# Sample stage: the Vector engine's per-step order, with the two copies of finished attention outputs out of PSUM placed elsewhere in the step

A Trainium2 kernel in raw Bass, reviewed for correctness before it was run.

## The reference

~~~python
import jax, jax.numpy as jnp
from jax import lax
import numpy as np
D_MODEL = 1024
BATCH = 1
SEQ = 1024
DEPTH = 1
DEC_BATCH = 8
DEC_SEQ = 8
PAST_LEN = 4096
PAGE_SIZE = 128
HEAD_DIM = 64
DILATED_GROUPS = ((128, 1), (512, 4), (2048, 16))
N_GROUPS = 3
H_A = 4
H_B = 4
D_A = N_GROUPS * H_A * HEAD_DIM
D_A_OUT = H_A * HEAD_DIM
D_B = H_B * HEAD_DIM
D_FF = 2816
CONV_W = 3
ROPE_THETA = 10000.0
EPS = 1e-6
Q_BLOCK = 128
SB_BIAS_INIT = -8.0
D_IN = 3 * D_A + 3 * D_B + 2 * D_MODEL
SPLITS = (D_A, 2 * D_A, 3 * D_A, 3 * D_A + D_B, 3 * D_A + 2 * D_B, 3 * D_A + 3 * D_B)
kernel_name = "hybrid_dilated_stickbreak_decoder_step"
def rmsnorm(x, g):
    xf = x.astype(jnp.float32)
    y = xf * lax.rsqrt(jnp.mean(xf * xf, axis=-1, keepdims=True) + EPS)
    return (y * g.astype(jnp.float32)).astype(x.dtype)
def rope(x, pos):
    half = HEAD_DIM // 2
    inv = ROPE_THETA ** (-jnp.arange(half, dtype=jnp.float32) / half)
    ang = pos.astype(jnp.float32)[:, None] * inv[None, :]
    cos = jnp.cos(ang)[:, None, :]
    sin = jnp.sin(ang)[:, None, :]
    xf = x.astype(jnp.float32)
    x1, x2 = xf[..., :half], xf[..., half:]
    return jnp.concatenate([x1 * cos - x2 * sin, x2 * cos + x1 * sin], axis=-1).astype(x.dtype)
def in_projection(x, pos, norm_g, w_in, b_gate):
    B, S, _ = x.shape
    h = rmsnorm(x, norm_g)
    z = h @ w_in
    qa, ka, va, qb, kb, vb, g = jnp.split(z, SPLITS, axis=-1)
    heads_a = (B, S, N_GROUPS * H_A, HEAD_DIM)
    qa = rope(qa.reshape(heads_a), pos).reshape(B, S, N_GROUPS, H_A, HEAD_DIM)
    ka = rope(ka.reshape(heads_a), pos).reshape(B, S, N_GROUPS, H_A, HEAD_DIM)
    va = va.reshape(B, S, N_GROUPS, H_A, HEAD_DIM)
    heads_b = (B, S, H_B, HEAD_DIM)
    qb, kb, vb = qb.reshape(heads_b), kb.reshape(heads_b), vb.reshape(heads_b)
    gate = jax.nn.sigmoid(g + b_gate).reshape(B, S, 2, D_MODEL)
    return qa, ka, va, qb, kb, vb, gate
def dilated_block(q, q_idx, k, v, window, dilation):
    n_keys = window // dilation + 1
    offs = jnp.arange(n_keys, dtype=jnp.int32) * dilation
    idx = q_idx[:, None] - offs[None, :]
    valid = idx >= 0
    idx_c = jnp.maximum(idx, 0)
    kg = k[:, idx_c]
    vg = v[:, idx_c]
    s = jnp.einsum('bqhd,bqjhd->bhqj', q, kg).astype(jnp.float32) * (HEAD_DIM ** -0.5)
    s = jnp.where(valid[None, None], s, -jnp.inf)
    lse = jax.nn.logsumexp(s, axis=-1)
    p = jnp.exp(s - lse[..., None])
    o = jnp.einsum('bhqj,bqjhd->bqhd', p.astype(v.dtype), vg)
    return o, lse.transpose(0, 2, 1)
def dilated_mixture(q, groups):
    outs, lses = [], []
    for g, (window, dilation) in enumerate(DILATED_GROUPS):
        k, v, q_idx = groups[g]
        o, lse = dilated_block(q[:, :, g], q_idx, k, v, window, dilation)
        outs.append(o)
        lses.append(lse)
    w = jax.nn.softmax(jnp.stack(lses, axis=0), axis=0)
    o = jnp.einsum('gbqh,gbqhd->bqhd', w.astype(outs[0].dtype), jnp.stack(outs, axis=0))
    B, Q = q.shape[:2]
    return o.reshape(B, Q, D_A_OUT)
def stick_breaking_block(q, q_pos, k, v, k_pos, sb_bias):
    z = jnp.einsum('bqhd,blhd->bhql', q, k).astype(jnp.float32) * (HEAD_DIM ** -0.5)
    z = z + sb_bias.astype(jnp.float32)[None, :, None, None]
    mask = (k_pos[None, :] < q_pos[:, None])[None, None]
    log_1m = jnp.where(mask, jax.nn.log_sigmoid(-z), 0.0)
    suffix = lax.cumsum(log_1m, axis=3, reverse=True) - log_1m
    a = jnp.where(mask, jnp.exp(jax.nn.log_sigmoid(z) + suffix), 0.0)
    o = jnp.einsum('bhql,blhd->bqhd', a.astype(v.dtype), v)
    B, Q = q.shape[:2]
    return o.reshape(B, Q, D_B)
def conv_ffn(h, conv_buf, w_up, conv_w, conv_b, w_down):
    u = h @ w_up
    u_ext = jnp.concatenate([conv_buf.astype(u.dtype), u], axis=1)
    S = u.shape[1]
    c = conv_b + conv_w[0] * u_ext[:, 0:S]
    for i in range(1, CONV_W):
        c = c + conv_w[i] * u_ext[:, i:i + S]
    a, b = jnp.split(c, 2, axis=-1)
    return (jax.nn.gelu(a) * b) @ w_down, u_ext[:, -(CONV_W - 1):]
def finish_block(x, o_a, o_b, gate, conv_buf, lw):
    (norm1_g, w_in, b_gate, w_proj_a, w_proj_b, w_o, norm2_g, w_up, conv_w, conv_b, w_down,
     sb_bias) = lw
    m = gate[:, :, 0] * (o_a @ w_proj_a) + gate[:, :, 1] * (o_b @ w_proj_b)
    x = x + m @ w_o
    f, new_conv = conv_ffn(rmsnorm(x, norm2_g), conv_buf, w_up, conv_w, conv_b, w_down)
    return x + f, new_conv
def prompt_layer(x, lw):
    B, S, _ = x.shape
    sb_bias = lw[11]
    pos = jnp.arange(S, dtype=jnp.int32)
    qa, ka, va, qb, kb, vb, gate = in_projection(x, pos, lw[0], lw[1], lw[2])
    nb = S // Q_BLOCK
    pos_blocks = pos.reshape(nb, Q_BLOCK)
    qa_blocks = qa.reshape(B, nb, Q_BLOCK, N_GROUPS, H_A, HEAD_DIM).transpose(1, 0, 2, 3, 4, 5)
    qb_blocks = qb.reshape(B, nb, Q_BLOCK, H_B, HEAD_DIM).transpose(1, 0, 2, 3, 4)
    def a_body(args):
        q_blk, q_idx = args
        return dilated_mixture(q_blk, [(ka[:, :, g], va[:, :, g], q_idx) for g in range(N_GROUPS)])
    def b_body(args):
        q_blk, q_pos = args
        return stick_breaking_block(q_blk, q_pos, kb, vb, pos, sb_bias)
    o_a = lax.map(a_body, (qa_blocks, pos_blocks)).transpose(1, 0, 2, 3).reshape(B, S, D_A_OUT)
    o_b = lax.map(b_body, (qb_blocks, pos_blocks)).transpose(1, 0, 2, 3).reshape(B, S, D_B)
    conv0 = jnp.zeros((B, CONV_W - 1, 2 * D_FF), x.dtype)
    y, new_conv = finish_block(x, o_a, o_b, gate, conv0, lw)
    kv_a = jnp.stack([ka, va], axis=3)
    new_kva = [kv_a[:, S - min(w, S):, g] for g, (w, _) in enumerate(DILATED_GROUPS)]
    new_kvb = jnp.stack([kb, vb], axis=2)
    return y, new_kva, new_kvb, new_conv
def sample_layer(x, kva_bufs, kvb_pool, page_table, conv_buf, lw):
    B, Sd, _ = x.shape
    sb_bias = lw[11]
    past_len = page_table.shape[1] * PAGE_SIZE
    pos = past_len + jnp.arange(Sd, dtype=jnp.int32)
    qa, ka, va, qb, kb, vb, gate = in_projection(x, pos, lw[0], lw[1], lw[2])
    groups, new_kva = [], []
    for g in range(N_GROUPS):
        buf = kva_bufs[g]
        lg = buf.shape[1]
        new_rows = jnp.stack([ka[:, :, g], va[:, :, g]], axis=2)
        full = jnp.concatenate([buf.astype(new_rows.dtype), new_rows], axis=1)
        groups.append((full[:, :, 0], full[:, :, 1], lg + jnp.arange(Sd, dtype=jnp.int32)))
        new_kva.append(full[:, -lg:])
    o_a = dilated_mixture(qa, groups)
    past = kvb_pool[page_table].reshape(B, past_len, 2, H_B, HEAD_DIM)
    new_kvb = jnp.stack([kb, vb], axis=2)
    full_b = jnp.concatenate([past.astype(new_kvb.dtype), new_kvb], axis=1)
    k_pos = jnp.arange(past_len + Sd, dtype=jnp.int32)
    o_b = stick_breaking_block(qb, pos, full_b[:, :, 0], full_b[:, :, 1], k_pos, sb_bias)
    y, new_conv = finish_block(x, o_a, o_b, gate, conv_buf, lw)
    return y, new_kva, new_kvb, new_conv
def setup_inputs(seed: int = 0) -> dict:
    key = jax.random.key(seed)
    ks = jax.random.split(key, 24)
    f32 = jnp.float32
    def nrm(k, shape, scale):
        return jax.random.normal(k, shape, f32) * scale
    n_pages = PAST_LEN // PAGE_SIZE
    n_used = DEC_BATCH * n_pages
    n_pool = n_used + max(1, n_used // 4)
    perm = jax.random.permutation(ks[0], n_pool)
    page_table = perm[:n_used].reshape(DEC_BATCH, n_pages).astype(jnp.int32)
    win = [min(w, PAST_LEN) for (w, _) in DILATED_GROUPS]
    return {
        "x_prompt": nrm(ks[1], (BATCH, SEQ, D_MODEL), 1.0),
        "x_sample": nrm(ks[2], (DEC_BATCH, DEC_SEQ, D_MODEL), 1.0),
        "cache_kva1": nrm(ks[3], (DEPTH, DEC_BATCH, win[0], 2, H_A, HEAD_DIM), 1.0),
        "cache_kva2": nrm(ks[4], (DEPTH, DEC_BATCH, win[1], 2, H_A, HEAD_DIM), 1.0),
        "cache_kva3": nrm(ks[5], (DEPTH, DEC_BATCH, win[2], 2, H_A, HEAD_DIM), 1.0),
        "cache_kvb": nrm(ks[6], (DEPTH, n_pool, PAGE_SIZE, 2, H_B, HEAD_DIM), 1.0),
        "cache_conv": nrm(ks[7], (DEPTH, DEC_BATCH, CONV_W - 1, 2 * D_FF), 1.0),
        "page_table": page_table,
        "norm1_g": 1.0 + nrm(ks[8], (DEPTH, D_MODEL), 0.02),
        "w_in": nrm(ks[9], (DEPTH, D_MODEL, D_IN), D_MODEL ** -0.5),
        "b_gate": nrm(ks[10], (DEPTH, 2 * D_MODEL), 0.02),
        "w_proj_a": nrm(ks[11], (DEPTH, D_A_OUT, D_MODEL), D_A_OUT ** -0.5),
        "w_proj_b": nrm(ks[12], (DEPTH, D_B, D_MODEL), D_B ** -0.5),
        "w_o": nrm(ks[13], (DEPTH, D_MODEL, D_MODEL), D_MODEL ** -0.5),
        "norm2_g": 1.0 + nrm(ks[14], (DEPTH, D_MODEL), 0.02),
        "w_up": nrm(ks[15], (DEPTH, D_MODEL, 2 * D_FF), D_MODEL ** -0.5),
        "conv_w": nrm(ks[16], (DEPTH, CONV_W, 2 * D_FF), CONV_W ** -0.5),
        "conv_b": nrm(ks[17], (DEPTH, 2 * D_FF), 0.02),
        "w_down": nrm(ks[18], (DEPTH, D_FF, D_MODEL), D_FF ** -0.5),
        "sb_bias": SB_BIAS_INIT + nrm(ks[20], (DEPTH, H_B), 0.1),
        "norm_f_g": 1.0 + nrm(ks[19], (D_MODEL,), 0.02),
    }
def reference(x_prompt, x_sample, cache_kva1, cache_kva2, cache_kva3, cache_kvb, cache_conv,
              page_table, norm1_g, w_in, b_gate, w_proj_a, w_proj_b, w_o, norm2_g, w_up,
              conv_w, conv_b, w_down, sb_bias, norm_f_g):
    xp, xs = x_prompt, x_sample
    p_kva1, p_kva2, p_kva3, p_kvb, p_conv = [], [], [], [], []
    s_kva1, s_kva2, s_kva3, s_kvb, s_conv = [], [], [], [], []
    for i in range(DEPTH):
        lw = (norm1_g[i], w_in[i], b_gate[i], w_proj_a[i], w_proj_b[i], w_o[i], norm2_g[i],
              w_up[i], conv_w[i], conv_b[i], w_down[i], sb_bias[i])
        xp, kva_p, kvb_p, conv_p = prompt_layer(xp, lw)
        xs, kva_s, kvb_s, conv_s = sample_layer(
            xs, [cache_kva1[i], cache_kva2[i], cache_kva3[i]], cache_kvb[i], page_table,
            cache_conv[i], lw)
        p_kva1.append(kva_p[0]); p_kva2.append(kva_p[1]); p_kva3.append(kva_p[2])
        p_kvb.append(kvb_p); p_conv.append(conv_p)
        s_kva1.append(kva_s[0]); s_kva2.append(kva_s[1]); s_kva3.append(kva_s[2])
        s_kvb.append(kvb_s); s_conv.append(conv_s)
    y_prompt = rmsnorm(xp, norm_f_g)
    y_sample = rmsnorm(xs, norm_f_g)
    return (y_prompt, y_sample,
            jnp.stack(p_kva1), jnp.stack(p_kva2), jnp.stack(p_kva3), jnp.stack(p_kvb), jnp.stack(p_conv),
            jnp.stack(s_kva1), jnp.stack(s_kva2), jnp.stack(s_kva3), jnp.stack(s_kvb), jnp.stack(s_conv))
_drawn_inputs = setup_inputs
def setup_inputs(seed=0):
    import zlib
    import numpy as np
    out = dict(_drawn_inputs(seed))
    spreads = {}
    factors = {'cache_kvb': 25.984,
     'norm1_g': 2.986,
     'b_gate': 8.0,
     'w_proj_b': 26.384,
     'norm2_g': 2.781,
     'conv_b': 3.682,
     'sb_bias': 64.0,
     'norm_f_g': 8.059}
    for name, (base, spread) in spreads.items():
        noise = np.random.default_rng([zlib.crc32(name.encode()), seed]).standard_normal(out[name].shape)
        drawn = base * np.exp(spread * noise) if base else spread * noise
        out[name] = __import__('jax').numpy.asarray(drawn.astype(out[name].dtype))
    for name, factor in factors.items():
        out[name] = (out[name] * factor).astype(out[name].dtype)
    return out
~~~

## The kernel before

This version passed the check below.

Parts that the change does not touch are left out, as marked.

~~~python
from contextlib import ExitStack, contextmanager
import concourse.bass as bass
import numpy as np
from concourse import mybir
F32 = mybir.dt.float32
F32R = mybir.dt.float32r
I32 = mybir.dt.int32
ALU = mybir.AluOpType
ACT = mybir.ActivationFunctionType
AX = mybir.AxisListType
ds = bass.ds
P = 128
D = 1024
KD = D // P
SEQ = 1024
QT = SEQ // P
NB = 8
NS = 8
SROWS = NB * NS
ROWS = SEQ + SROWS
RT = QT + 1
HD = 64
PAST = 4096
PAGE = 128
PAGES = PAST // PAGE
NPOOL = 320
FF = 2816
FT = FF // P
ZC = 3072
WCH = 512
QA, KA, VA, QB, KB, VB = 0, 768, 1536, 2304, 2560, 2816
EPS = 1e-6
SQRT = "sqrt_and_others"
SLOTS = 4
Z_MAX = 41.0
SCALE = HD ** -0.5
BIG = -1e30
EXP_LN = "natural_log_exp_and_others"
WINDOWS = (128, 512, 2048)
DILATIONS = (1, 4, 16)
CHUNK = 364
ROWCHUNKS = ((0, CHUNK), (CHUNK, 2 * CHUNK), (2 * CHUNK, ROWS))
FRONT = 2 * CHUNK
KH, SIDE = KD // 2, ROWS // 2
PLAIN_UP = 3
UNITS = FT - PLAIN_UP
FH = FT // 2
# ... lines 48 to 53 left out
def shape_constants():
    pos = np.concatenate([np.arange(SEQ), *[np.tile(PAST + np.arange(NS), NB)] * 2]).astype(np.float32)
# ... lines 56 to 94 left out
class Store:
    def __init__(self, nc, ctx, stage):
        self.nc, self.ctx, self.stage, self.sems = nc, ctx, stage, []
    def sb(self, name, shape, dt=F32):
        return self.ctx.enter_context(self.nc.sbuf_tensor(f"{self.stage}_{name}", shape, dt))
    def psum(self, name, cols):
        return self.ctx.enter_context(self.nc.psum_tensor(f"{self.stage}_{name}", [P, cols], F32))
    def sem(self, name):
        self.sems.append(self.nc.alloc_semaphore(f"{self.stage}_{name}"))
# ... lines 104 to 119 left out
SLOT_OF = {"S1": 0, "A22": 1, "S4": 2, "A11": 4, "A12": 5, "S2": 6, "S3": 7}
USER_OF = {"A11": "P1", "A12": "P2", "S4": "P3", "A22": "P4", "S1": "P5", "S2": "P6", "S3": "P7"}
SUM_OF = {"S3": 1, "S2": 2, "S1": 3, "S4": 4}
# ... lines 123 to 129 left out
def front_stage(nc, K, a, o, hT_hi, hT_lo, zs, gs, td, copied):
    with stage(nc, "fr") as s:
        w_in, b_gate = a["w_in"], a["b_gate"]
        XS, WS = 3, 3
        words = lambda *shape: [P, *shape]
        def shared(*sets):
            got, most = [], max(sum(int(np.prod(shape[1:])) for _, shape, _ in tiles) for tiles in sets)
            for tiles in sets:
                with ExitStack() as ctx:
                    for name, shape, dt in tiles:
                        got.append(ctx.enter_context(nc.sbuf_tensor(f"fr_{name}", shape, dt)))
# ... lines 141 to 186 left out
        NZ, NU = 6, D // P
        ROPED = (2, 3, 4)
        LASTZ = NZ - 1
# ... lines 190 to 192 left out
        HC = WCH // 2
# ... lines 194 to 802 left out
def prompt_dilated_stage(nc, K, a, zs, ls, oTd):
    with stage(nc, "pd") as s:
# ... lines 805 to 808 left out
        UNITS = [(g, t) for g in range(3) for t in range(QT)]
        H, N = len(UNITS), 2 * len(UNITS)
# ... lines 811 to 827 left out
        LAG = H // 2
        LOADS = [(0, 0), (0, 1), (1, None), (2, None)]
# ... lines 830 to 1071 left out
def prompt_stick_stage(nc, K, G, a, zs, oTd, extra_pool):
    with stage(nc, "ps") as s:
# ... lines 1074 to 1094 left out
        ORDER = (0, 1, 4, 6, 7, 5, 3, 2)
        TURN_NEW, SCORE_NEW, SUM_NEW = 2, 4, 6
        PAIRS = [(qt, hp) for qt in ORDER for hp in range(2)]
        new_tiles = [range(max(ORDER[:u], default=-1) + 1, qt + 1) for u, qt in enumerate(ORDER)]
        LONG = max(p for p, (qt, _) in enumerate(PAIRS) if qt >= QT // 2)
        N = len(PAIRS)
# ... lines 1101 to 1169 left out
        def _(act):
# ... lines 1171 to 1180 left out
            def take_odds(n):
                L = length(n // 2)
                act.wait_ge(z_done, 2 * wave_after(n // 2) + n % 2 - 1)
                act.activation(odds[:, n % 8, 0:L], odds[:, n % 8, 0:L], ACT.Exp, scale=SCALE).then_inc(odds_done, 1)
            def soften(n):
                L = length(n // 2)
# ... lines 1187 to 1190 left out
            def leave(n):
                L = length(n // 2)
# ... lines 1193 to 1235 left out
        def _(dve):
# ... lines 1237 to 1292 left out
            def scan(n):
                L = length(n // 2)
# ... lines 1295 to 1298 left out
            def weigh(n):
                L = length(n // 2)
# ... lines 1301 to 1483 left out
def sample_stage(nc, K, G, a, zs, oTd, early):
    with stage(nc, "sm") as s:
        C = 4 * NS
        HALF = PAGES // 2
        STICK = 2 * NB
        STEPS = STICK + NB
# ... lines 1490 to 1512 left out
        near_done, o_done, x_ready, x_done = (s.sem(n) for n in ("near_done", "o_done", "x_ready", "x_done"))
        wp_hi_done, o_hi_done, samples_hi_done, split_done = (s.sem(n) for n in ("wp_hi_done", "o_hi_done", "samples_hi_done", "split_done"))
        block = s.ctx.enter_context(nc.Block())
        def is_stick(k):
            return k % 3 < 2
        def stick(k):
            return k // 3 * 2 + k % 3
        def landed(k, g):
            return sum(64 if is_stick(i) else 16 for i in range(k % SLOTS, k + 1, SLOTS))
        def page(k, i):
            return page_group(G, k, i // 4)[:, i % 4, :]
        @block.sync
        def _(sp):
            sp.dma_start(fold[:, :], a["fold"]).then_inc(small_in, 16)
            sp.dma_start(after[:, :], a["after"]).then_inc(small_in, 16)
            sp.dma_start(same[:, :], a["every"]).then_inc(small_in, 16)
            sp.dma_start(mask[:, :], a["maskd"]).then_inc(small_in, 16)
            load_pages(sp, G, a, (0, 1), 3, 4)
            for g in range(3):
                sp.dma_start(vnew[C + g * NS:C + (g + 1) * NS, :, :],
                             zs[SEQ:ROWS, VA + g * 256:VA + g * 256 + 256].rearrange("(b i) c -> i b c", i=NS)).then_inc(vnew_in, 16)
            load_pages(sp, G, a, (0, 1), 4, STEPS, v_done)
            sp.wait_ge(v_done, STEPS - 2)
            sp.wait_ge(K["dilated_stored"], 32)
            sp.wait_ge(G["o_stored"], 16)
            for half, (w, part_in) in enumerate(((a["w_proj_a"], early["first_in"]), (a["w_proj_b"], early["rest_in"]))):
                for q in range(2 * half, 2 * half + 2):
                    sp.dma_start(early["wp_raw"][:, q, :], w[q % 2 * P:q % 2 * P + P, :]).then_inc(part_in, 16)
                for q in range(2 * half, 2 * half + 2):
                    sp.dma_start(early["oT"][:, q, 0:SEQ], oTd[:, q, :]).then_inc(part_in, 16)
            sp.wait_ge(early["first_in"], 64)
            sp.wait_ge(early["rest_in"], 64)
        @block.gpsimd
        def _(pool):
            load_pages(pool, G, a, (2, 3), 3, STEPS, v_done)
        def move(eng, k, e):
            u, bank = e % 2, e % 4 * 512
            n = 512 if is_stick(k) or e < 6 else P
            eng.wait_ge(turned, k * 8 + e - 7)
            eng.wait_ge(z_ready, k)
            dst, src = kt[:, u, e // 2, 0:n], tbank[:, bank:bank + n]
            if u == 0:
                eng.activation(dst, src, ACT.Copy).then_inc(moved[0], 1)
            else:
                eng.tensor_copy(dst, src).then_inc(moved[1], 1)
        @block.scalar
        def _(act):
            act.preload_act_table_set(EXP_LN)
            for k in range(STEPS):
                u, more = k % 2, k + 1 < STEPS
                if is_stick(k):
                    m = stick(k)
                    v = m % 2
                    act.wait_ge(z_done, k + 1)
                    act.activation(odds[:, u, :], odds[:, u, :], ACT.Exp, scale=SCALE).then_inc(odds_done, 1)
                    act.wait_ge(odds_done, m + 1)
                    if m >= 2:
                        act.wait_ge(scanned, m - 1)
                    act.activation(soft[:, v, :], odds[:, u, :], ACT.Ln, bias=1.0).then_inc(soft_done, 1)
                    if more:
                        move(act, k + 1, 0)
                    act.wait_ge(scanned, m + 1)
                    if m >= 2:
                        act.wait_ge(a_done, k - 2)
                    act.activation(left[:, v, :], suffix[:, v, :], ACT.Exp, scale=-1.0).then_inc(left_done, 1)
                    if more:
                        move(act, k + 1, 2)
                        move(act, k + 1, 4)
                        move(act, k + 1, 6)
                    act.wait_ge(nbias_done, m + 1)
                    if k >= 2:
                        act.wait_ge(o_done, k - 1)
                    act.activation(factor[:, u:u + 1], nbias[:, v:v + 1], ACT.Exp).then_inc(factor_done, 1)
                else:
                    b = k // 3
                    w = b % 2
                    act.wait_ge(nm_done, b + 1)
                    if b >= 2:
                        act.wait_ge(share_done, b - 1)
                    act.activation(odds[:, u, :], odds[:, u, :], ACT.Exp, bias=nm[:, w:w + 1], scale=SCALE,
                                   accum_out=den[:, w:w + 1]).then_inc(a_done, 1)
                    if more:
                        for e in range(0, 8, 2):
                            move(act, k + 1, e)
                    act.wait_ge(peak_done, b + 1)
                    act.wait_ge(o_done, k - 1)
                    act.activation(factor[:, u:u + 1], peak[:, w:w + 1], ACT.Exp).then_inc(factor_done, 1)
            act.wait_ge(early["first_in"], 64)
            for q in range(2):
                act.activation(early["wp_hi"][:, q, :], early["wp_raw"][:, q, :], ACT.Copy).then_inc(wp_hi_done, 1)
            for q in range(2):
                act.activation(early["o_hi"][:, q, 0:SEQ], early["oT"][:, q, 0:SEQ], ACT.Copy).then_inc(o_hi_done, 1)
            act.preload_act_table_set(SQRT)
            act.wait_ge(early["rest_in"], 64)
            for q in range(2, 4):
                act.activation(early["wp_hi"][:, q, :], early["wp_raw"][:, q, :], ACT.Copy).then_inc(wp_hi_done, 1)
            act.wait_ge(x_done, 4 * (2 * NB - 1))
            act.activation(early["oT"][:, 2:4, SEQ:ROWS], oT[:, :, :], ACT.Copy).then_inc(split_done, 1)
            act.wait_ge(x_done, 4 * 2 * NB)
            act.activation(early["o_hi"][:, :, SEQ:ROWS], oT_a[:, :, :], ACT.Copy).then_inc(samples_hi_done, 1)
        @block.vector
        def _(dve):
            def exponents(k):
                u = k % 2
                dve.wait_ge(z_ready, k + 1)
                if k >= 2:
                    dve.wait_ge(a_turned, k - 1)
                dve.tensor_scalar(odds[:, u, :], zbank[:, u * 512:u * 512 + 512], bias_z[:, :], Z_MAX / SCALE,
                                  ALU.add, ALU.min).then_inc(z_done, 1)
            def suffix_sums(k):
                m, v = stick(k), stick(k) % 2
                dve.wait_ge(soft_done, m + 1)
                if m >= 2:
                    dve.wait_ge(carry_ready, m)
                    dve.wait_ge(left_done, m - 1)
                dve.tensor_tensor_scan(out=suffix[:, v, ::-1], data0=soft[:, v, ::-1],
                                       data1=K["ones"][:, 0:1].to_broadcast([P, 512]), initial=0.0,
                                       op0=ALU.add, op1=ALU.mult).then_inc(scanned, 1)
            def weights(k):
                u, m = k % 2, stick(k)
                dve.wait_ge(left_done, m + 1)
                dve.tensor_tensor(odds[:, u, :], odds[:, u, :], left[:, m % 2, :], ALU.mult).then_inc(a_done, 1)
            def carried(k):
                m, v = stick(k), stick(k) % 2
                dve.wait_ge(carry_ready, m + 1)
                if m >= 2:
                    dve.wait_ge(factor_done, k - 2)
                dve.scalar_tensor_tensor(out=nbias[:, v:v + 1], in0=carry_sum, scalar=-1.0,
                                         in1=total[:, m // 2:m // 2 + 1], op0=ALU.mult, op1=ALU.subtract).then_inc(nbias_done, 1)
            def maxima(k):
                u, b = k % 2, k // 3
                w = b % 2
                dve.wait_ge(z_ready, k + 1)
                dve.wait_ge(a_turned, k - 1)
                if b >= 2:
                    dve.wait_ge(peak_done, b - 1)
                    dve.wait_ge(mx_turned, b - 1)
                    dve.wait_ge(a_done, k - 5)
                dve.tensor_tensor_reduce(out=odds[:, u, :], in0=zbank[:, u * 512:u * 512 + 512], in1=mask[:, :], scale=1.0,
                                         scalar=-3e38, op0=ALU.add, op1=ALU.max, accum_out=mx[:, w:w + 1]).then_inc(z_done, 1)
                dve.wait_ge(z_done, k + 1)
                dve.tensor_scalar(nm[:, w:w + 1], mx[:, w:w + 1], -SCALE, None, ALU.mult).then_inc(nm_done, 1)
            def tops(k):
                b = k // 3
                dve.wait_ge(mx_turned, b + 1)
                dve.tensor_reduce(top[:, :], maxima_row.rearrange("p (g c) -> p c g", g=4), AX.X, ALU.max).then_inc(top_found, 1)
                dve.wait_ge(top_found, b + 1)
                if b >= 2:
                    dve.wait_ge(top_spread, b - 1)
                dve.tensor_copy(tops4[:, b % 2, :, :], top[:, :].unsqueeze(1).to_broadcast([1, 4, C])).then_inc(top_done, 1)
            def peaks(k):
                b = k // 3
                w = b % 2
                dve.wait_ge(top_spread, b + 1)
                dve.wait_ge(nm_done, b + 1)
                if b >= 2:
                    dve.wait_ge(factor_done, k - 5)
                dve.scalar_tensor_tensor(out=peak[:, w:w + 1], in0=top_sum, scalar=-SCALE, in1=nm[:, w:w + 1],
                                         op0=ALU.mult, op1=ALU.subtract).then_inc(peak_done, 1)
            def move_weights(k):
                u = k % 2
                dve.wait_ge(a_turned, k + 1)
                if k >= 2:
                    dve.wait_ge(v_done, k - 1)
                dve.tensor_copy(awT[:, u, :, :].rearrange("p j c -> p (j c)"), abank[:, :]).then_inc(a_moved, 1)
            def read_out(k):
                u, b = k % 2, k // 3
                w = b % 2
                dve.wait_ge(v_done, k + 1)
                dve.wait_ge(factor_done, k + 1)
                if b:
                    dve.wait_ge(x_ready, 2 * b - 1 if k % 3 == 0 else 2 * b)
                if not is_stick(k):
                    dve.wait_ge(a_done, k + 1)
                    dve.tensor_tensor(share[:, w:w + 1], den[:, w:w + 1], factor[:, u:u + 1], ALU.mult).then_inc(share_done, 1)
                dve.tensor_scalar(out[:, k % 3, :], obank[:, 0:256], factor[:, u:u + 1], None,
                                  ALU.mult).then_inc(o_done, 1)
            def place(b):
                dve.wait_ge(x_ready, 2 * b + 1)
                for hp in range(2):
                    for h in range(2):
                        part, c = slice(h * HD, h * HD + HD), hp * C + (2 * hp + h) * NS
                        dve.tensor_copy(oT[part, hp, b * NS:b * NS + NS], xbank[part, c:c + NS]).then_inc(x_done, 1)
            def place_shared(b):
                dve.wait_ge(x_ready, 2 * b + 2)
                dve.reciprocal(parts[:, :], xbank[:, 2 * C:3 * C]).then_inc(least_done, 1)
                dve.wait_ge(least_done, b + 1)
                for hp in range(2):
                    for h in range(2):
                        part, c = slice(h * HD, h * HD + HD), (2 * hp + h) * NS
                        dve.tensor_tensor(oT_a[part, hp, b * NS:b * NS + NS], xbank[part, hp * C + c:hp * C + c + NS],
                                          parts[part, c:c + NS], ALU.mult).then_inc(x_done, 1)
            for k in range(STEPS):
                more = k + 1 < STEPS
                if is_stick(k):
                    exponents(k)
                    suffix_sums(k)
                    if more:
                        move(dve, k + 1, 1)
                    weights(k)
                    if k >= 4 and k % 3 == 1:
                        place(k // 3 - 1)
                    if more:
                        move(dve, k + 1, 3)
                    if k:
                        read_out(k - 1)
                    if more:
                        move(dve, k + 1, 5)
                        move(dve, k + 1, 7)
                    carried(k)
                    move_weights(k)
                else:
                    maxima(k)
                    if more:
                        move(dve, k + 1, 1)
                    read_out(k - 1)
                    if more:
                        move(dve, k + 1, 3)
                    if k >= 5:
                        place_shared(k // 3 - 1)
                    if more:
                        move(dve, k + 1, 5)
                        move(dve, k + 1, 7)
                    tops(k)
                    move_weights(k)
                    peaks(k)
            def rest_wp(q):
                dve.wait_ge(wp_hi_done, q + 1)
                dve.tensor_tensor(early["wp_lo"][:, q, :], early["wp_raw"][:, q, :], early["wp_hi"][:, q, :].bitcast(F32),
                                  ALU.subtract).then_inc(split_done, 1)
            def rest_o(q):
                dve.wait_ge(o_hi_done, q + 1)
                dve.tensor_tensor(early["o_lo"][:, q, 0:SEQ], early["oT"][:, q, 0:SEQ], early["o_hi"][:, q, 0:SEQ].bitcast(F32),
                                  ALU.subtract).then_inc(split_done, 1)
            dve.wait_ge(early["first_in"], 64)
            rest_wp(0)
            rest_wp(1)
            rest_o(0)
            place(NB - 1)
            read_out(STEPS - 1)
            rest_o(1)
            place_shared(NB - 1)
            dve.wait_ge(samples_hi_done, 1)
            dve.tensor_tensor(early["o_lo"][:, 0:2, SEQ:ROWS], oT_a[:, :, :], early["o_hi"][:, :, SEQ:ROWS].bitcast(F32),
                              ALU.subtract).then_inc(split_done, 1)
            dve.wait_ge(split_done, 6)
        @block.tensor
        def _(pe):
            def turn(k):
                for e in range(8):
                    g, hp = e // 2, e % 2
                    i = (k - 1) * 8 + e
                    if hp == 0:
                        pe.wait_ge(G["page_in"][k % SLOTS][g], landed(k, g))
                    if i >= 4:
                        pe.wait_ge(moved[hp], i // 2 - 1)
                    for j in range(4 if is_stick(k) or g < 3 else 1):
                        last = pe.transpose(tbank[:, e % 4 * 512 + j * P:e % 4 * 512 + j * P + P],
                                            page(k, 4 * g + j)[:, hp * P:hp * P + P], K["ident"][:, :])
                    last.then_inc(turned, 1)
            def scores(k):
                for hp in range(2):
                    if k:
                        pe.wait_ge(moved[hp], 4 * k)
                if k >= 2:
                    pe.wait_ge(z_done, k - 1)
                z0, b = k % 2 * 512, k // 3
                if is_stick(k):
                    for hp in range(2):
                        if hp == 1 and k % 3 == 0 and k:
                            spread_tops(k - 1)
                        for g in range(4):
                            last = pe.matmul(zbank[C * g:C * g + C, z0:z0 + 512], qpad[:, 6 + hp, b, :],
                                             kt[:, hp, g, :], start=(hp == 0), stop=(hp == 1), tile_position=(0, C * g))
                else:
                    for hp in range(2):
                        for j in range(4):
                            pe.matmul(zbank[C * j:C * j + C, z0:z0 + P], qpad[:, 2 + hp, b, :], kt[:, hp, 0, j * P:j * P + P],
                                      start=(hp == 0), stop=False, tile_position=(0, C * j), skip_group_check=True)
                        for j in range(4):
                            pe.matmul(zbank[C * j:C * j + C, z0 + P:z0 + 3 * P], qpad[:, 4 + hp, b, :],
                                      kt[:, hp, 1 + j // 2, j % 2 * 2 * P:j % 2 * 2 * P + 2 * P],
                                      start=False, stop=False, tile_position=(0, C * j), skip_group_check=True)
                        for j in range(4):
                            pe.matmul(zbank[C * j:C * j + C, z0 + 3 * P:z0 + 4 * P], qpad[:, hp, b, :], kt[:, hp, 3, 0:P],
                                      start=False, stop=(hp == 1), tile_position=(0, C * j), skip_group_check=True)
                    for g in range(3):
                        for hp in range(2):
                            c = z0 + 3 * P + C + g * NS
                            last = pe.matmul(zbank[0:C, c:c + NS], qpad[:, 2 * g + hp, b, :],
                                             new_kT[:, 2 * g + hp, b * NS:b * NS + NS], start=(hp == 0), stop=(hp == 1),
                                             tile_position=(0, 0), skip_group_check=True)
                last.then_inc(z_ready, 1)
            def carry(k):
                m = stick(k)
                pe.wait_ge(scanned, m + 1)
                if k:
                    pe.wait_ge(o_done, k)
                late = m % 2 == 0
                last = pe.matmul(carry_sum, after[:, :], suffix[:, m % 2, 0:1], start=True, stop=late)
                if not late:
                    last = pe.matmul(carry_sum, same[:, :], suffix[:, (m - 1) % 2, 0:1], start=False, stop=True)
                last.then_inc(carry_ready, 1)
            def turn_maxima(k):
                b = k // 3
                pe.wait_ge(z_done, k + 1)
                pe.wait_ge(o_done, k)
                if b:
                    pe.wait_ge(x_done, 4 * 2 * b)
                pe.transpose(maxima_row, mx[:, b % 2:b % 2 + 1], K["ident"][:, :]).then_inc(mx_turned, 1)
            def spread_tops(k):
                b = k // 3
                pe.wait_ge(top_done, b + 1)
                pe.matmul(top_sum, tops4[:, b % 2, :, :].rearrange("p g c -> p (g c)"), K["ones"][0:1, 0:1],
                          start=True, stop=True).then_inc(top_spread, 1)
            def turn_weights(k):
                pe.wait_ge(a_done, k + 1)
                if k:
                    pe.wait_ge(a_moved, k)
                for j in range(4):
                    last = pe.transpose(abank[:, j * P:j * P + P], odds[:, k % 2, j * P:j * P + P], K["ident"][:, :])
                last.then_inc(a_turned, 1)
            def values(k):
                u = k % 2
                if k:
                    pe.wait_ge(o_done, k)
                pe.wait_ge(a_moved, k + 1)
                if is_stick(k):
                    pe.wait_ge(nbias_done, stick(k) + 1)
                else:
                    pe.wait_ge(peak_done, k // 3 + 1)
                def add(g, w, v, first, final, row=0):
                    return pe.matmul(obank[C * g:C * g + C, 0:256], w, v, start=first, stop=final,
                                     tile_position=(row, C * g), skip_group_check=True)
                if is_stick(k):
                    for j in range(4):
                        for g in range(4):
                            last = add(g, awT[:, u, j, C * g:C * g + C], page(k, 4 * g + j)[:, 256:512], j == 0, j == 3)
                else:
                    b = k // 3
                    if b == 0:
                        pe.wait_ge(vnew_in, 48)
                    for j, at in enumerate((lambda g: g, lambda g: 4 + 2 * g, lambda g: 5 + 2 * g)):
                        for g in range(4):
                            add(g, awT[:, u, j, C * g:C * g + C], page(k, at(g))[:, 256:512], j == 0, False)
                    for g in range(4):
                        part = slice(C * g, C * g + C)
                        last = add(g, awT[part, u, 3, part], page(k, 12)[part, 256:512], False, g > 0, C * g)
                        if g == 0:
                            last.then_inc(near_done, 1)
                    pe.wait_ge(near_done, b + 1)
                    last = add(0, awT[C:C + 3 * NS, u, 3, 0:C], vnew[C:C + 3 * NS, b, :], False, True, C)
                last.then_inc(v_done, 1)
            def turn_out(b):
                pe.wait_ge(o_done, 3 * b + 2)
                if b:
                    pe.wait_ge(x_done, 4 * 2 * b)
                for hp in range(2):
                    x = xbank[:, hp * C:hp * C + C]
                    pe.matmul(x, new_v[:, hp * P:hp * P + P], new_aw[:, b, :], start=True, stop=False)
                    for u in range(2):
                        last = pe.matmul(x, out[:, u, hp * P:hp * P + P], fold[:, :], start=False, stop=(u == 1))
                last.then_inc(x_ready, 1)
            def turn_out_shared(b):
                pe.wait_ge(o_done, 3 * b + 3)
                pe.wait_ge(x_done, 4 * (2 * b + 1))
                for hp in range(2):
                    pe.matmul(xbank[:, hp * C:hp * C + C], out[:, 2, hp * P:hp * P + P], fold[:, :], start=True, stop=True)
                pe.matmul(xbank[:, 2 * C:3 * C], share[:, b % 2:b % 2 + 1].to_broadcast([P, P]), fold[:, :],
                          start=True, stop=True).then_inc(x_ready, 1)
            scores(0)
            pe.wait_ge(small_in, 64)
            for k in range(STEPS):
                if k + 1 < STEPS:
                    turn(k + 1)
                if is_stick(k):
                    carry(k)
                else:
                    turn_maxima(k)
                turn_weights(k)
                if k + 1 < STEPS:
                    scores(k + 1)
                if k + 1 == STEPS:
                    spread_tops(k)
                values(k)
                if k >= 3 and is_stick(k):
                    (turn_out if k % 3 == 0 else turn_out_shared)(k // 3 - 1)
                if k + 1 == STEPS:
                    turn_out(NB - 1)
            turn_out_shared(NB - 1)
def tail_stage(nc, K, a, o, zs, gs, early, x2d, fd, sd, td):
    with stage(nc, "tl") as s:
        HC = D // 2
        YS = 4
        words = lambda *shape: [P, *shape]
        def shared(*sets):
            got, most = [], max(sum(int(np.prod(shape[1:])) for _, shape, _ in tiles) for tiles in sets)
            for tiles in sets:
                with ExitStack() as ctx:
                    for name, shape, dt in tiles:
                        got.append(ctx.enter_context(nc.sbuf_tensor(f"tl_{name}", shape, dt)))
            s.sb(f"room{len(s.sems)}_{sets[0][0][0]}", [P, most])
            return got
        oT, wp_raw, wp_hi, wp_lo, o_lo, o_hi01 = (early[n] for n in ("oT", "wp_raw", "wp_hi", "wp_lo", "o_lo", "o_hi"))
        _, _, _, _, o_hi23, x2, wo1_hi, wo1_lo, X_hi, X_lo, u1, c, _, t_tmp, _, kept, y, junk, gain_f = shared(
            (("room_oT", words(4, ROWS), F32), ("room_raw", words(4, D), F32), ("room_wp", words(4, D), F32),
             ("room_o", words(2, ROWS), F32), ("o_hi23", words(2, ROWS), F32R)),
            (("x2", words(RT, D), F32), ("wo1_hi", words(KD, HC), F32R), ("wo1_lo", words(KD, HC), F32R)),
            (("X_hi", words(3, KH, SIDE), F32R), ("X_lo", words(3, KH, SIDE), F32R), ("u1", words(2, ROWS), F32),
             ("c", words(2, ROWS), F32)),
            (("room_X", words(5, KH, SIDE), F32), ("t_tmp", words(KH, SIDE), F32)),
            (("room_x2", words(RT, D), F32), ("kept", words(4, 512), F32), ("y", words(YS, D), F32), ("junk", words(D), F32),
             ("gain_f", words(D), F32)))
        o_hi = [o_hi01[:, 0, :], o_hi01[:, 1, :], o_hi23[:, 0, :], o_hi23[:, 1, :]]
        gate, part, gain, xn, u0, t_one, _, raw1, fs_raw, fs0 = shared(
            (("gate", words(2, ROWS), F32), ("part", words(2, ROWS), F32)),
            (("gain", words(D), F32), ("xn", words(2, D), F32)),
            (("u0", words(2, ROWS), F32), ("t_one", words(KH, SIDE), F32)),
            (("room_u0", words(2, ROWS), F32), ("raw1", words(KD, 2 * P), F32)),
            (("fs_raw", words(FH, SROWS), F32), ("fs0", words(FH, 2 * SROWS), F32R)))
# ... lines 1933 to 1974 left out
        SECOND = (QT, *range(QT))
# ... lines 1976 to 1996 left out
        TILES = (0, 1, 2, 3, QT, 4, 5, 6, 7)
        FIRST = 5
        DOWN = ("P1", "P6", "P2", "P5", "P3", "P7", "P4")
        STEPS = len(DOWN) * FH
        LEAD = 5
        NORMS = ((0, 5), (5, 6), (6, 7), (7, 8), (8, 9))
        LAST = 2 * ((UNITS - 1) % 2)
        TURNS = (2 - LAST, 3 - LAST, 6, 7, 4, 5)
        S_BANKS = (LAST, LAST + 1)
        HALF1, HALF2 = slice(SROWS // 2, SIDE), slice(SIDE, SROWS // 2 + SEQ)
        QUARTERS = {"P1": ((0, 0),), "P6": ((0, 1), (1, 0), (1, 1)), "P2": ((0, 0),), "P5": ((0, 1), (1, 1)), "P3": ((0, 1),),
                    "P7": ((1, 0), (1, 1)), "P4": ((1, 0),)}
        ADDS = [(name, r, quarter) for name in DOWN for pairs in (
            [(r, q) for r in range(4) for q in QUARTERS[name]] if name != "P6" else [(r, q) for q in QUARTERS[name] for r in range(4)],)
            for r, quarter in pairs]
        ADDED = {what: n + 1 for n, what in enumerate(ADDS)}
# ... lines 2013 to 2965 left out
def program(nc, a, o, scratch):
    zs, gs, oTd = scratch["zs"], scratch["gs"], scratch["oTd"]
    with ExitStack() as ctx:
        s = Store(nc, ctx, "all")
        K = {}
# ... lines 2971 to 2977 left out
        with ExitStack() as c1:
            E = Store(nc, c1, "early")
            early = {"oT": E.sb("oT", [P, 4, ROWS]), "wp_raw": E.sb("wp_raw", [P, 4, D]),
                     "wp_hi": E.sb("wp_hi", [P, 4, D], F32R), "o_hi": E.sb("o_hi", [P, 2, ROWS], F32R)}
        with ExitStack() as c1:
            E = Store(nc, c1, "split")
# ... lines 2984 to 2986 left out
        with ExitStack() as c1:
# ... lines 2988 to 2994 left out
            G = {"pages": s1.sb("pages", [P, PAGES, 512]), "odds": s1.sb("odds", [P, 8, SEQ]), "soft": s1.sb("soft", [P, 4, SEQ]),
# ... lines 2996 to 3010 left out
def kernel(**inputs):
# ... lines 3012 to 3016 left out
    feeds = {
# ... lines 3018 to 3025 left out
        "stick_bias": c(np.tile(np.repeat(arr("sb_bias").reshape(4), NS), 4).reshape(P, 1)), "norm_f_g": arr("norm_f_g"),
# ... lines 3027 to 3039 left out
    for name, v in feeds.items():
        arrays["in_" + name] = v
        a[name] = nc.dram_tensor("in_" + name, v.shape, mybir.dt.from_np(v.dtype), kind="ExternalInput").ap()
    for name, shape in outs.items():
        o[name] = nc.dram_tensor("out_" + name, shape, F32, kind="ExternalOutput").ap()
    scratch = {"zs": nc.dram_tensor("zs", (ROWS, ZC), F32, kind="Internal").ap(),
               "gs": nc.dram_tensor("gs", (2 * D // P, P, ROWS), F32, kind="Internal").ap(),
               "ls": nc.dram_tensor("ls", (2, SEQ, 6), F32, kind="Internal").ap(),
               "x2d": nc.dram_tensor("x2d", (ROWS, D), F32, kind="Internal").ap(),
               "td": nc.dram_tensor("td", (FH, P, 4, 512), F32, kind="Internal").ap(),
               "sd": nc.dram_tensor("sd", (4, FH, P, 512), F32, kind="Internal").ap(),
               "fd": nc.dram_tensor("fd", (FT, P, ROWS), F32, kind="Internal").ap(),
               "oTd": nc.dram_tensor("oTd", (P, 4, SEQ), F32, kind="Internal").ap()}
# ... lines 3053 to 3065 left out
~~~

## The change

The Vector program of `sample_stage` is reordered: the small evacuations of `xbank` are placed elsewhere in the step. In every second stick step, `place` now runs after `move_weights`, so the page moves, the read-out and the weight move come sooner. In the dilated steps, `place_shared` runs directly after `maxima`, so that `x_done`, which `turn_maxima` waits for, rises earlier. The arithmetic, the semaphores and the Tensor program stay as they were.

~~~diff
--- before.py
+++ after.py
@@ -1709,10 +1709,8 @@
                     suffix_sums(k)
                     if more:
                         move(dve, k + 1, 1)
                     weights(k)
-                    if k >= 4 and k % 3 == 1:
-                        place(k // 3 - 1)
                     if more:
                         move(dve, k + 1, 3)
                     if k:
                         read_out(k - 1)
@@ -1720,17 +1718,19 @@
                         move(dve, k + 1, 5)
                         move(dve, k + 1, 7)
                     carried(k)
                     move_weights(k)
+                    if k >= 4 and k % 3 == 1:
+                        place(k // 3 - 1)
                 else:
                     maxima(k)
+                    if k >= 5:
+                        place_shared(k // 3 - 1)
                     if more:
                         move(dve, k + 1, 1)
                     read_out(k - 1)
                     if more:
                         move(dve, k + 1, 3)
-                    if k >= 5:
-                        place_shared(k // 3 - 1)
                     if more:
                         move(dve, k + 1, 5)
                         move(dve, k + 1, 7)
                     tops(k)
~~~

## The check

The check is the build for the chip, then a run in the instruction-level simulator with its race detector on. The run must end, and the outputs must be finite and agree with the reference within bounds. The ways it can end:

A. it passes
B. a data race: two accesses to the same memory (SBUF, PSUM or DRAM) that nothing orders, a PSUM bank conflict among them
C. a semaphore race: a wait that different increments can meet, or an increment or clear that is not ordered with a wait and can change what the wait sees
D. deadlock or hang: instructions wait on each other for ever, whether the build finds the cycle, the simulator stops, or the run times out
E. NaN or inf turns up in an output or on the way
F. wrong values: finite, but they differ from the reference by more than the check allows
G. a read of memory that was never written or still holds another tile's data, or an access out of bounds
H. the build refuses the kernel: no space, an operand or instruction that the hardware rules do not allow, or a check of the builder such as low-precision accumulation
I. the chip stops the program with an error

## The review, before the run

**Counts and progress.** `place` and `place_shared` each still add 4 to `x_done`, alternating, for 64 in total. The waits on 4(2b+1) and 8b, and ScalarE's waits on 60 and 64, keep their meaning.

Trip k=4:
- `place(0)` needs `x_ready` 1, from `turn_out(0)` at the end of Tensor step 3.
- `turn_out_shared(0)` ends Tensor step 4 and needs `x_done` 4, which `place(0)` gives at the end of Vector step 4.

Trip k=5:
- `place_shared(0)` needs `x_ready` 2.
- Nothing Tensor does up to the end of its step 4 needs Vector step 5. `scores(5)` needs `moved` 20, and `values(4)` needs `a_moved` 5, `nbias_done` 4 and `o_done` 4. All of these come in step 4.
- `turn(6)` reaches its wait for `move(6,1)` only after that.

No cycle appears, and k=22 and k=23 follow the same pattern. The order of increments on `moved`, `o_done` and `a_moved` is unchanged, so no wait becomes ambiguous.

**SBUF buffers.** `out[:, 0:2]` is protected by `read_out`'s `x_ready` wait, and `share` by its order ahead of `turn_out_shared`. `parts` is guarded by `least_done` between its write and its reads, and by the `x_ready` wait before it is written again. `oT` and `oT_a` are read by ScalarE only at 60 and 64. These are safe.

**PSUM layout.** The declarations are not shown, but the indices fix the budget:
- `tbank` reaches column 3·512+512 = 2048.
- `zbank` uses 1024 columns.
- `abank` uses 512 columns.

That is seven of the eight banks. `obank[:, 0:256]`, the 96 columns of `xbank`, `carry_sum`, `maxima_row` and `top_sum` must therefore share the last bank. The waits agree: `carry` waits `o_done` although it writes one column, and `turn_maxima` waits both `o_done` and `x_done`. The Trainium skill's "PSUM — Partial Sum Buffer" page says a Tensor write and a Vector read of one bank and quadrant collide even at disjoint columns, so the ordering must hold per bank.

**`place_shared` at its new place.** After `turn_out_shared(0)`, Tensor runs `turn(6)` into `tbank`. It then meets `pe.wait_ge(x_done, 4 * 2 * b)` in `turn_maxima(5)` before it writes the shared bank again. This is ordered.

**`place` at its new place.** This deserves the least trust. Before, `place(0)` stood ahead of `read_out(3)`. `carry(4)` and `values(4)` both wait `o_done` 4, which `read_out(3)` raises, so they came after the `xbank` reads by Vector program order. No explicit `x_done` wait was needed.

Now `read_out(3)`, `carried(4)` and `move_weights(4)` all come first. `carry(4)` is still ordered, since `carried(4)` waits for it. `values(4)` waits for these three:
- `o_done` 4
- `a_moved` 5
- `nbias_done` 4

All three have been raised before `place(0)` starts. Tensor may then write `obank[C * g:C * g + C, 0:256]` in all four quadrants while Vector reads `xbank[part, c:c + NS]` in the same bank.

In the other direction, `place(0)` waits only `x_ready` 1, not `v_done` 5. Tensor's first `x_done` wait in this step is in `turn_out_shared(0)`, after `values(4)`. Neither access is ordered before the other. The same gap occurs at k = 4, 7, …, 22.

`scores(5)` lies between on Tensor and may often delay `values(4)` past the four small copies. That is timing, not a semaphore. A detector that only looked at actual overlap, or only at equal bytes, could miss it.

**Numerics.** The columns should be disjoint and the `xbank` sums are closed before the reads. A `start=True` from `carry(4)` or `values(4)` clears written bits, not data. If the run got through, the values should agree.

Chances: A 0.16, B 0.77, C 0.01, D 0.02, E 0.01, F 0.01, G 0.01, H 0.005, I 0.005.

Forecast: B

## The result

The version failed with a data race.

~~~text
PsumBankConflict: PSUM bank conflict (core 0): PE WRITE(sm_small) and the earlier DVE READ(sm_small) both use PSUM bank 7, partitions 0-31, and nothing orders them: the earlier instruction is DVE instruction #976 and engine PE is only synchronized with DVE instructions through #973. Two engines may not access one 2048-byte PSUM bank within the same 32-partition quadrant at the same time, reads included and whether or not their bytes overlap (here partitions 0-63 on DVE and 0-31 on PE): the bank is one single-ported RAM per partition and the hardware does not arbitrate. On trn2 the NEFF runs to completion and NRT reports TRAINIUM_NC_ERROR_TYPE_PSUM_COLLISION (NRT_EXEC_COMPLETED_WITH_ERR, code 1004), a colliding read can return corrupted data and a colliding Activation or DVE write is mostly dropped; measured for every pairing of a PE write, an Activation read or write and a DVE read or write in one block, clean across quadrants and across banks. Order the two with a semaphore wait, or put them on different banks. (neuron-cc's scheduler fences such pairs, in a pass concourse does not run; Tile serializes the accesses to each PSUM bank.)
Prior Instruction I-12008 : DVE TensorCopy out=[dt.float32@sm_oT_set+64:[[128, 64], [1, 8]]] in=[dt.float32@sm_small_set+312:[[512, 64], [1, 8]]]  update:S[sm_x_done]++1
Current Instruction I-13186 :  PE Matmult wait:S[sm_nbias_done]>=4 out=[dt.float32@sm_small_set:[[512, 32], [1, 256]]] in=[dt.float32@pg_pages_set+256:[[16384, 128], [1, 256]], dt.float32@sm_awT_set:[[1024, 128], [1, 32]]] start_tensor_calc=True stop_tensor_calc=False tile_size=(128, 32) tile_position=(0, 0) 
~~~

## The repair

A later version passed the same check. Against the failing version:

~~~diff
--- before.py
+++ after.py
@@ -1701,32 +1701,32 @@
                     for h in range(2):
                         part, c = slice(h * HD, h * HD + HD), (2 * hp + h) * NS
                         dve.tensor_tensor(oT_a[part, hp, b * NS:b * NS + NS], xbank[part, hp * C + c:hp * C + c + NS],
                                           parts[part, c:c + NS], ALU.mult).then_inc(x_done, 1)
             for k in range(STEPS):
                 more = k + 1 < STEPS
                 if is_stick(k):
                     exponents(k)
                     suffix_sums(k)
+                    if k >= 4 and k % 3 == 1:
+                        place(k // 3 - 1)
                     if more:
                         move(dve, k + 1, 1)
                     weights(k)
                     if more:
                         move(dve, k + 1, 3)
                     if k:
                         read_out(k - 1)
                     if more:
                         move(dve, k + 1, 5)
                         move(dve, k + 1, 7)
                     carried(k)
                     move_weights(k)
-                    if k >= 4 and k % 3 == 1:
-                        place(k // 3 - 1)
                 else:
                     maxima(k)
                     if k >= 5:
                         place_shared(k // 3 - 1)
                     if more:
                         move(dve, k + 1, 1)
                     read_out(k - 1)
                     if more:
                         move(dve, k + 1, 3)
~~~

## Which parts matter

Each of these was run through the same check:

- only the part of the repair at lines 1710 to 1710 (from `if more:`) of the failing version: failed with a data race, as before
- only the part of the repair at lines 1722 to 1723 (from `if k >= 4 and k % 3 == 1:`) of the failing version: deadlocked ("DeadlockException: Deadlock detected! / simulate(): machine quiescent with 22 timeline(s) still parked — deadlock: /   core 0 I-10212: parked on SemWait { wait: SyncWait { sync_type: semaphore, id: 145, ant_name: Some("sm_v_done"), wait_mode: sem_ge_imm, wait_value: Some(6), wait_reg: None }, receive_overhead_ns: 8 }")

## Why

**The two accesses.** The matmul in the message waits `nbias_done` at 4. In `values(k)` that wait is `stick(k) + 1`, so `stick(k)` is 3 and k is 4. Its 256 output columns start at `sm_small` offset 0, with `tile_position=(0, 0)` and `start_tensor_calc=True`. It is the first `add` of `values(4)`, with j = 0 and g = 0, writing `obank` on partitions 0-31.

The copy writes `sm_oT_set+64`, eight columns on partitions 0-63. `oT[part, hp, b * NS:b * NS + NS]` has 64 columns per `hp`, so this is hp = 1, h = 0, b = 0: the third copy of `place(0)`. Its column in `xbank` is `hp * C + (2 * hp + h) * NS` = 32 + 16 = 48, so `xbank` starts at 312 − 48 = 264. Columns 0-255 and 312-319 are disjoint, but both lie in bank 7, and partitions 0-31 are common to both.

**Why nothing orders them.** In the failing version Vector step 4 runs `read_out(3)`, `carried(4)`, `move_weights(4)` and then `place(0)`. `values(4)` waits for `o_done` 4, `a_moved` 5 and `nbias_done` 4. Those three come from exactly the instructions that precede `place(0)`.

The message agrees. Tensor is synchronized through Vector #973, which fits `move_weights(4)`, and the third copy after it is #976.

Tensor's next `x_done` wait is in `turn_out_shared(0)`, after `values(4)`. In the other direction, `place(0)` waits only `x_ready` 1, which `turn_out(0)` raised at the end of Tensor step 3. So the bank has no order either way.

The version before had `place(0)` ahead of `read_out(3)`. The wait for `o_done` 4 in `values(4)` then covered the copies through Vector program order. The move lost that implied edge.

**The repair.** It puts `place(k // 3 - 1)` directly after `suffix_sums(k)` and removes the later call. `place(0)` is again ahead of `read_out(3)`, so both `carry(4)` and `values(4)`, which wait `o_done` 4, follow its reads. This is a real order by semaphore and not a silenced check.

Both hunks are needed:

- With only the early call added, the late call remained after `move_weights(k)`. The run failed with a data race as before; its message is not printed.
- With only the late call removed, the copies for b = 0 to 6 vanish and the run deadlocked.

In the second case, in code order, Tensor stands in `turn_out_shared(0)` at the end of step 4. Vector stands in `place_shared(0)`, after `maxima(5)` in step 5. Tensor waits for `x_done` 4, whose first source in Vector program order is now `place_shared(0)`. That waits for `x_ready` 2, which only `turn_out_shared(0)` raises.

`values(5)` is then never reached, so `v_done` stops at 5. This agrees with the printed instruction parked on `v_done` 6, though the text does not name its engine. It may be a page load, whose body is left out.

**Not involved.** The new place of `place_shared`, directly after `maxima(k)`, stays in the version that passes. `turn_maxima(5)` waits `x_done` 8 before Tensor writes that bank again.

**Open.** Keeping the late call and adding an `x_done` wait to `values` is another possible cure (not run). The same count applies at k = 7, 10, …, 22, but the one report printed is for k = 4.

## On a chip

Yes, it could do harm if the two accesses overlap in time. The skill page on PSUM says that a Tensor write and a Vector read in one bank and quadrant raise `PSUM_COLLISION` even at disjoint columns, that the run ends with status 1004, and that colliding reads mostly return wrong data, which here would go into `oT`. Whether they would overlap on a chip depends on timing that no run above shows.

## The review in hindsight

The forecast was right, and so was the place. The deciding step was to list the waits of `values(4)` and set them against the new Vector order: "All three have been raised before `place(0)` starts." The tool's #973 and #976 fit that statement.

Two earlier steps made it possible. The review counted seven banks for `tbank`, `zbank` and `abank` and concluded that `obank` and `xbank` share the eighth; the message names bank 7 and `sm_small`. It also asked what had ordered the pair before, and found the answer in program order ahead of `read_out(3)`, not in an explicit `x_done` wait.

It cleared `place_shared` by naming the `x_done` wait in `turn_maxima(5)`, and the passing version keeps that move. It cleared `carry(4)` through `carried(4)`, and the reported write is indeed the one in `values(4)`. No real flaw shows against the evidence.

## What to carry to other kernels

When an instruction is moved later within one engine's program, list every semaphore raised by the instructions it now follows, and check whether another engine used one of them as proof that the moved access was finished. Do this per PSUM bank and quadrant, not per column range: small tiles packed into one bank depend on each other's waits. Before deleting or duplicating such an access, count its increments, because here the missing `x_done` increments turned the race into a deadlock.
